# A change to a kernel

A Trainium2 kernel in raw Bass. Each change is traced through the code before it is run; then its result is given, and at the end why.

## The inputs

From the reference program:

~~~python
D_MODEL = 1024
BATCH = 1
SEQ = 256
DEPTH = 2
HEAD_DIM = 64
RWKV_W = D_MODEL // 4
RWKV_H = RWKV_W // HEAD_DIM
ATT_W = 3 * D_MODEL // 8
ATT_H = ATT_W // HEAD_DIM
GLA_W = D_MODEL - RWKV_W - ATT_W
GLA_H = GLA_W // HEAD_DIM
RWKV_DECAY_RANK = 32
RWKV_AAA_RANK = 32
RWKV_GATE_RANK = 64
RWKV_VRES_RANK = 16
RWKV_GN_EPS = 64e-5
GLA_GATE_RANK = 16
GLA_GATE_TAU = 16.0
GLA_CHUNK = 64
DILATED_BRANCHES = ((128, 1), (512, 4), (2048, 16))
ATT_BLOCK = 128
ROPE_THETA = 500000.0
ROPE_DIMS = HEAD_DIM // 4
FFN_DENSE = 2816
N_EXPERTS = 8
TOP_K = 2
FFN_EXPERT = 3584
RMS_EPS = 1e-5
NEG_INF = -1e30
RWKV_SPLITS = (RWKV_W, RWKV_W, RWKV_W, RWKV_DECAY_RANK, RWKV_AAA_RANK, RWKV_GATE_RANK)
ATT_SPLITS = (ATT_W, ATT_W, ATT_W)
GLA_SPLITS = (GLA_W, GLA_W, GLA_W, GLA_GATE_RANK, GLA_W)
RWKV_COLS = 3 * RWKV_W + RWKV_DECAY_RANK + RWKV_AAA_RANK + RWKV_GATE_RANK
ATT_COLS = 3 * ATT_W
GLA_COLS = 4 * GLA_W + GLA_GATE_RANK
IN_COLS = RWKV_COLS + ATT_COLS + GLA_COLS
~~~

The reference program's inputs, by name, type and shape:

~~~text
x: float32 [1, 256, 1024]
positions: int32 [1, 256]
mix_norm_g: float32 [2, 1024]
w_in: float32 [2, 1024, 3600]
rwkv_mu: float32 [2, 896]
rwkv_w0: float32 [2, 256]
rwkv_w2: float32 [2, 32, 256]
rwkv_a0: float32 [2, 256]
rwkv_a2: float32 [2, 32, 256]
rwkv_g2: float32 [2, 64, 256]
rwkv_k_k: float32 [2, 256]
rwkv_k_a: float32 [2, 256]
rwkv_r_k: float32 [2, 4, 64]
rwkv_ln_g: float32 [2, 256]
rwkv_ln_b: float32 [2, 256]
rwkv_v0: float32 [1, 256]
rwkv_v1: float32 [1, 256, 16]
rwkv_v2: float32 [1, 16, 256]
gla_gate_up: float32 [2, 16, 384]
gla_gate_b: float32 [2, 384]
gla_norm_g: float32 [2, 64]
w_out: float32 [2, 1024, 1024]
ffn_norm_g: float32 [2, 1024]
ffn_w_gate: float32 [1, 1024, 2816]
ffn_w_up: float32 [1, 1024, 2816]
ffn_w_down: float32 [1, 2816, 1024]
moe_router: float32 [1, 1024, 8]
moe_w_gate: float32 [1, 8, 1024, 3584]
moe_w_up: float32 [1, 8, 1024, 3584]
moe_w_down: float32 [1, 8, 3584, 1024]
final_norm_g: float32 [1024]
~~~

## The kernel

This version passes the check below. Parts that the changes do not touch are left out, as marked.

~~~python
from contextlib import ExitStack
import concourse.bass as bass
from concourse import mybir
F32 = mybir.dt.float32
I32 = mybir.dt.int32
ALU = mybir.AluOpType
ACT = mybir.ActivationFunctionType
AX = mybir.AxisListType
P = 128
D = 1024
KB = D // P
T = 256
NT = T // P
HD = 64
CH = 64
NCH = T // CH
RP, AP3, GP = 2, 3, 3
AW = GW = 384
FFN, FEXP, NE = 2816, 3584, 8
FT, ET = FFN // P, FEXP // P
NM = NE * ET
DECAY = 0.6065306597126334
RMS_EPS, GN_EPS = 1e-5, 64e-5
PI = 3.14159265358979
ROUND = 12582912.0
C1, C2, C3 = 6.28125, 1.9350051879882812e-03, 3.0198680390e-07
RING = 4
SLOT = 3072
CHUNKS = (("r0", "r1", "k0"), ("k1", "v0", "v1"), ("wag", "aq0", "aq1"), ("aq2", "ak0", "ak1"), ("ak2", "gd"),
          ("av",), ("gq0", "gq1", "gq2"), ("gk0", "gk1", "gk2"), ("gv",), ("og0", "og1", "og2"))
WIDTH = {"gd": 16, "av": AW, "gv": GW}
UNITS = (("r0", "r1"), ("k0", "k1"), ("v0", "v1"), ("wag",), ("aq0", "aq1"), ("aq2", "ak0"), ("ak1", "ak2"), ("gd",),
         ("av", 0), ("av", 1), ("gq0", "gq1"), ("gq2", "gk0"), ("gk1", "gk2"), ("gv", 0), ("gv", 1), ("og0", "og1"),
         ("og2",))
NU = len(UNITS)
CHUNK_OF, COL_OF, CHUNK_W = {}, {}, []
for _c, _tiles in enumerate(CHUNKS):
    _at = 0
    for _n in _tiles:
# ... lines 40 to 42 left out
LAST_UNIT = [max(u for u, unit in enumerate(UNITS) if any(n in CHUNKS[c] for n in unit)) for c in range(len(CHUNKS))]
OUT_K = (3, 3, 2)
NCI, NCO = len(CHUNKS), len(OUT_K)
LAYER_LOADS = (NCI + NCO + FT, NCI + NCO)
LAYER0 = (0, LAYER_LOADS[0])
MOE0 = sum(LAYER_LOADS)
assert MOE0 % RING == 0 and ET % RING == 0
PCOL, _at = {}, 0
for _n, _w in (("mix_g", 8), ("ffn_g", 8), ("mu", 7), ("w0", 2), ("a0", 2), ("kk", 2), ("ka", 2), ("rk", 2),
               ("lng", 2), ("lnb", 2), ("v0", 2), ("gb", 3), ("gn", 1), ("fin", 8)):
    PCOL[_n] = _at
    _at += _w
NPAR = _at
CCOL, _at = {}, 0
for _n, _w in (("ident", 128), ("ones", 128), ("strict", 128), ("incl", 128), ("lev", 6 * 128), ("rot", 128),
               ("blk", 128), ("lnw", 384), ("reset", 768), ("freq", 1), ("tri8", 64)):
    CCOL[_n] = _at
    _at += _w
NCON = _at
def constants():
    import numpy as np
    c = np.zeros((P, NCON), np.float32)
    def put(name, a):
        c[:a.shape[0], CCOL[name]:CCOL[name] + a.shape[1]] = a
    j, i = np.arange(P)[:, None], np.arange(P)[None, :]
    same = j // CH == i // CH
    put("ident", j == i)
    put("ones", np.ones((P, P)))
# ... lines 71 to 81 left out
        w += (qi >= kj) & (qi % dil == kj % dil) & (qi // dil - kj // dil <= window // dil)
    lw = np.where(w > 0, np.log(np.maximum(w, 1)), -1e30)
    put("lnw", np.concatenate([lw[:P, :P], lw[P:, :]], axis=1))
    put("reset", np.broadcast_to((np.arange(768) % CH != 0)[None, :], (P, 768)))
    half = 8
    inv = np.float32(500000.0) ** (-np.arange(half, dtype=np.float32) / np.float32(half))
    f = np.zeros((P, 1), np.float32)
    for p in range(P):
        if p % HD < 16:
            f[p] = inv[p % 8]
    put("freq", f)
    e = np.arange(8)
    put("tri8", np.broadcast_to((e[None, :] < e[:, None]).reshape(1, 64), (P, 64)))
    return c
def build_trunk(nc, xT, pos, con, par, lora, small, v1, router, w_in, w_out, w_ffn, w_moe, out):
    with ExitStack() as ctx:
        def sb(name, shape, dt=F32):
            return ctx.enter_context(nc.sbuf_tensor(name, shape, dt))
        sems = {}
        def S(name):
            if name not in sems:
                sems[name] = ctx.enter_context(nc.semaphore(name))
            return sems[name]
        ring = sb("ring", [P, RING, SLOT])
        hT = sb("hT", [P, KB, T])
        uT = sb("uT", [P, KB, T])
# ... lines 108 to 121 left out
        ypad = sb("ypad", [P, 7, T + 1])
        ym = sb("ym", [P, 7, T])
        aqk = sb("aqk", [P, 6, T])
        av = sb("av", [P, NT, AW])
        gqk = sb("gqk", [P, 6, T])
# ... lines 127 to 129 left out
        tw = sb("tw", [P, T])
# ... lines 131 to 142 left out
        tokm = sb("tokm", [P, 4, NT, 256])
        MT = sb("MT", [P, 2, 4, P])
        X = sb("X", [P, 2, 4, P])
        Y = sb("Y", [P, 2, 4, P])
        T1 = sb("T1", [P, 2, 4, P])
        ML = sb("ML", [P, 2, 4, P])
        wt = sb("wt", [P, RP, T])
        st = sb("st", [P, GP, P])
        bank = [ctx.enter_context(nc.psum_tensor(f"bank{i}", [P, 512], F32)) for i in range(8)]
        L_, Li, cs = tmpA, tmpB, tmpC
        nv, c0, uu = tmpA, tmpB, kk
        gE = MT[:, :, :, :].rearrange("p a b c -> p (a b c)")[:, 0:768]
# ... lines 155 to 157 left out
        gM = ML[:, :, :, :].rearrange("p a b c -> p (a b c)")[:, 0:768]
        ktok = tokm[:, :, :, :].rearrange("p a b c -> p (a b c)")[:, 0:768].rearrange("p (t c) -> p t c", t=NT)
        gatt = ym[:, :, :].rearrange("p a b -> p (a b)")[:, 0:1536].rearrange("p (g m c) -> p g m c", g=2, m=6)
        sc = ypad[:, :, :].rearrange("p a b -> p (a b)")[:, 0:768].rearrange("p (b c) -> p b c", b=2)
        pt = ypad[:, :, :].rearrange("p a b -> p (a b)")[:, 768:1536].rearrange("p (b c) -> p b c", b=2)
        lgc = sb("lgc", [P, GP, NCH])
        mxn = sb("mxn", [P, 2, NT])
        den = sb("den", [P, 2, NT])
        rden = sb("rden", [P, 2, NT])
        sil = gE[:, 0:512].rearrange("p (b t) -> p b t", b=2)
        hac = gEi[:, 0:512].rearrange("p (b t) -> p b t", b=2)
        hraw = gS[:, 0:512].rearrange("p (b t) -> p b t", b=2)
        comb = ym[:, :, :].rearrange("p a b -> p (a b)")
        combB = sb("combB", [P, NE, T])
        rt = sb("rt", [P, NT, 5, 64])
        cT = sb("cT", [NE, T])
        def C(name, n=P, at=0):
            return cst[:, CCOL[name] + at:CCOL[name] + at + n]
        def PR(l, name, i=0):
            a = PCOL[name] + i
            return prm[:, l, a:a + 1]
        ident, ones, blk = C("ident"), C("ones"), C("blk")
        def flat(a):
            return a[:, :, :].rearrange("p a b -> p (a b)")
        def loaded(eng, j):
            eng.wait_ge(S(f"slot{j % RING}_loaded"), 16 * (j // RING + 1))
        def wslot(j, w):
            return ring[:, j % RING, 0:KB * w].rearrange("p (k c) -> p k c", k=KB)
        def gu_slot(s):
            return ring[:, s, 0:2 * D].rearrange("p (m k c) -> p m k c", m=2, k=KB)
        def dn_slot(s):
            return ring[:, s, 2 * D:3 * D].rearrange("p (k c) -> p k c", k=KB)
        pb, bs = bank[0:2], bank
# ... lines 191 to 193 left out
        def _(sp):
            sp.dma_start(hT[:, :, :], xT).then_inc(S("x_loaded"), 16)
            sp.dma_start(cst[:, :], con).then_inc(S("par_loaded"), 16)
            sp.dma_start(prm[:, :, :], par).then_inc(S("par_loaded"), 16)
            sp.dma_start(lor[:, :, :], lora).then_inc(S("par_loaded"), 16)
            sp.dma_start(sml[:, :, :], small).then_inc(S("par_loaded"), 16)
            sp.dma_start(v1s[:, :, :], v1).then_inc(S("par_loaded"), 16)
            sp.dma_start(rts[:, :, :], router).then_inc(S("par_loaded"), 16)
            def used(j):
                l = 0 if j < LAYER0[1] else 1
                i = j - LAYER0[l]
                if i < NCI:
                    sp.wait_ge(S("proj_done"), l * NU + LAST_UNIT[i] + 1)
                elif i < NCI + NCO:
                    sp.wait_ge(S("wout_used"), l * NCO + i - NCI + 1)
                else:
                    sp.wait_ge(S("down_done"), i - NCI - NCO + 1)
            def load(j, src, n):
                if j >= RING:
                    used(j - RING)
                sp.dma_start(ring[:, j % RING, 0:n], src).then_inc(S(f"slot{j % RING}_loaded"), 16)
            for l in range(2):
                at = 0
                for c in range(NCI):
                    load(LAYER0[l] + c, w_in[l, :, at:at + KB * CHUNK_W[c]], KB * CHUNK_W[c])
                    at += KB * CHUNK_W[c]
                at = 0
                for c in range(NCO):
                    load(LAYER0[l] + NCI + c, w_out[l, :, at:at + OUT_K[c] * D], OUT_K[c] * D)
                    at += OUT_K[c] * D
                if l == 0:
                    first = NCI + NCO
                    for c in range(RING):
                        load(first + c, w_ffn[c], SLOT)
                    with sp.Fori(0, FT // RING - 1) as it:
                        for s in range(RING):
                            sl = (first + s) % RING
                            sp.wait_ge(S("down_done"), it * RING + (s + 1))
                            sp.dma_start(ring[:, sl, :],
                                         w_ffn[bass.ds(it * RING + (RING + s), 1)].rearrange("a p n -> p (a n)"))\
                              .then_inc(S(f"slot{sl}_loaded"), 16)
                    for c in range(FT // RING * RING, FT):
                        load(first + c, w_ffn[c], SLOT)
            for c in range(RING):
                load(MOE0 + c, w_moe[c], SLOT)
            with sp.Fori(0, NM // RING - 1) as it:
                for s in range(RING):
                    sp.wait_ge(S("down_done"), it * RING + (FT + s + 1))
                    sp.dma_start(ring[:, s, :], w_moe[bass.ds(it * RING + (RING + s), 1)].rearrange("a p n -> p (a n)"))\
                      .then_inc(S(f"slot{s}_loaded"), 16)
            sp.wait_ge(S("final_ready"), 1)
            sp.dma_start(out, uT[:, :, :]).then_inc(S("stored"), 16)
            sp.wait_ge(S("stored"), 16)
        @block.gpsimd
        def _(pool):
            pool.dma_start(tmpA[:, 0, :].bitcast(I32), pos.partition_broadcast(P)).then_inc(S("pos_loaded"), 16)
            pool.wait_ge(S("par_loaded"), 96)
            for l in range(2):
                for lev in range(1, 6):
                    for g in range(2):
                        if lev == 1:
                            pool.wait_ge(S("mt_ready"), 2 * l + g + 1)
                        else:
                            pool.wait_ge(S("t1_done"), l * 10 + (lev - 2) * 2 + g + 1)
                        for m in range(4):
                            last = nc.gpsimd.tensor_tensor(ML[:, g, m, :], MT[:, g, m, :], C("lev", P, lev * P),
                                                           ALU.mult)
                        last.then_inc(S("level_part"), 1)
        @block.tensor
        def _(pe):
            mm = nc.tensor.matmul
            def norm(n):
                pe.wait_ge(S("sq_ready"), n + 1)
                for k in range(KB):
                    last = mm(bank[7][:, 0:T], ones, uT[:, k, :], start=(k == 0), stop=(k == KB - 1))
                last.then_inc(S("norm_summed"), 1)
# ... lines 270 to 295 left out
            def lora_up(l):
                pe.wait_ge(S("tw_ready"), l + 1)
                for b, (lo, hi) in ((2, (0, 32)), (3, (32, 64)), (4, (64, 128))):
                    for p in range(RP):
                        last = mm(bank[b][:, p * T:(p + 1) * T], lor[lo:hi, l, p * P:(p + 1) * P], tw[lo:hi, :],
                                  start=True, stop=True)
                    last.then_inc(S("lora_done"), 1)
# ... lines 303 to 312 left out
            def head_sum(sig, val, done, b, src, n=512):
                pe.wait_ge(S(sig), val)
                mm(bank[b][:, 0:n], blk, src, start=True, stop=True).then_inc(S(done), 1)
# ... lines 316 to 339 left out
            def level0(l):
                for g in range(2):
                    pe.wait_ge(S("y0_ready"), 2 * l + g + 1)
                    pe.wait_ge(S("tok_taken"), 4 * l + 4)
                    for m in range(4):
                        last = nc.tensor.transpose(bank[4 + g][:, m * P:(m + 1) * P], T1[:, g, m, :], ident)
                    last.then_inc(S("m0_done"), 1)
# ... lines 347 to 426 left out
            def group_norm(l):
                head_sum("ro_taken", l + 1, "mean_done", 2, flat(tmpC))
                head_sum("cen_ready", l + 1, "var_done", 3, flat(tmpB))
# ... lines 430 to 472 left out
            def gla(l):
# ... lines 474 to 518 left out
                mm(bank[2][:, :], blk, gS[:, 0:512], start=True, stop=True)
                mm(bank[3][:, 0:T], blk, gS[:, 512:768], start=True, stop=True).then_inc(S("gvar_done"), 1)
            def out_projection(l):
                pe.wait_ge(S("gmix_ready"), l + 1)
# ... lines 523 to 525 left out
                for c in range(NCO):
# ... lines 527 to 535 left out
                    last.then_inc(S("wout_used"), 1)
            def gate_up(slot, par):
                w = gu_slot(slot)
                for m in range(2):
                    for k in range(KB):
                        last = mm(bank[4 + par][:, m * T:(m + 1) * T], w[:, m, k, :], uT[:, k, :], start=(k == 0),
                                  stop=(k == KB - 1))
                last.then_inc(S("gate_up_done"), 1)
            def down(slot, par, first):
                w = dn_slot(slot)
                for m in range(KB):
                    last = mm(bank[m // 2][:, (m % 2) * T:(m % 2 + 1) * T], w[:, m, :], hac[:, par, :],
                              start=(first and m % 2 == 0), stop=False, skip_group_check=True)
                last.then_inc(S("down_done"), 1)
            def channel_mixer(n_chunks, load0, base):
                def gu(c, slot):
                    pe.wait_ge(S(f"slot{slot}_loaded"), 16 * ((load0 + c) // RING + 1) if isinstance(c, int) else c)
                first_slot = load0 % RING
                body = (n_chunks - 1) // RING * RING
                def step_gu(c, s, static):
                    slot = (first_slot + s) % RING
                    wrap = (first_slot + s) // RING
                    turn = (c - s) // RING if static else None
                    return slot, wrap, turn
                loaded(pe, load0)
                pe.wait_ge(S("act_ready"), base) if base else None
                gate_up(first_slot, 0)
                loaded(pe, load0 + 1)
                gate_up((first_slot + 1) % RING, 1)
                pe.wait_ge(S("act_ready"), base + 1)
                down(first_slot, 0, True)
                rounds = (n_chunks - 2) // RING
                def pair(gc, s, slot_load_value):
                    sg = (first_slot + 2 + s) % RING
                    sd = (first_slot + 1 + s) % RING
                    pe.wait_ge(S(f"slot{sg}_loaded"), slot_load_value)
                    pe.wait_ge(S("act_ready"), gc + (base - 1))
                    gate_up(sg, s % 2)
                    pe.wait_ge(S("act_ready"), gc + base)
                    down(sd, (s + 1) % 2, False)
                with pe.Fori(0, rounds) as it:
                    for s in range(RING):
                        n0 = (load0 + 2 + s) // RING + 1
                        pair(it * RING + (2 + s), s, (it + n0) * 16)
                for gc in range(2 + rounds * RING, n_chunks):
                    s = (gc - 2) % RING
                    pair(gc, s, 16 * ((load0 + gc) // RING + 1))
                pe.wait_ge(S("act_ready"), base + n_chunks)
                down((first_slot + n_chunks - 1) % RING, (n_chunks - 1) % 2, False)
            def route():
                pe.wait_ge(S("u_ready"), 4)
                for t in range(NT):
                    for k in range(KB):
                        last = mm(bank[6][:, t * NE:(t + 1) * NE], uT[:, k, t * P:(t + 1) * P], rts[:, k, :],
                                  start=(k == 0), stop=(k == KB - 1))
                last.then_inc(S("logits_done"), 1)
                pe.wait_ge(S("comb_ready"), 1)
                for t in range(NT):
                    last = nc.tensor.transpose(bank[7][0:NE, t * P:(t + 1) * P], rt[:, t, 4, 0:NE], ident)
                last.then_inc(S("combT_done"), 1)
                pe.wait_ge(S("combT_taken"), 1)
                for e in range(NE):
                    if e >= 2:
                        pe.wait_ge(S("combB_taken"), e - 1)
                    mm(bank[6 + e % 2][:, 0:T], ident[0:NE, e:e + 1].to_broadcast([NE, P]), cT[:, :], start=True,
                       stop=True).then_inc(S("combB_done"), 1)
            ym_r = ym
            pe.wait_ge(S("par_loaded"), 96)
            for l in range(2):
                norm(2 * l)
                for u in range(7):
                    project(l, u)
                lora_up(l)
                if l == 1:
                    value_residual()
                project(l, 7)
                project(l, 8)
                pe.wait_ge(S("sw_ready"), l + 1)
                head_sum("kk2_ready", l + 1, "kksum_done", 2, flat(tmpA))
# ... lines 615 to 632 left out
                for h in range(6):
                    if h < 5:
                        scores(l, h + 1)
                    attend(l, h)
                gla(l)
                out_projection(l)
                norm(2 * l + 1)
                if l == 0:
                    pe.wait_ge(S("u_ready"), 2)
                    channel_mixer(FT, NCI + NCO, 0)
                else:
                    route()
                    channel_mixer(NM, MOE0, FT)
            norm(4)
        @block.scalar
        def _(act):
            a = nc.scalar.activation
            chain = [0]
            def link(ins):
                chain[0] += 1
                ins.then_inc(S("act_step"), 1)
                act.wait_ge(S("act_step"), chain[0])
            def norm_std(n):
                act.wait_ge(S("norm_summed"), n + 1)
                a(std[:, :], bank[7][:, 0:T], ACT.Sqrt, scale=1.0 / D, bias=epsr[:, 0:1]).then_inc(S("std_ready"), 1)
            def take(l, u):
                unit = UNITS[u]
# ... lines 660 to 675 left out
                else:
                    dst, src = og[:, 2 * (u - 15):2 * (u - 15) + n, :], two
                a(dst, src, ACT.Copy).then_inc(S("proj_taken"), 1)
            act.wait_ge(S("par_loaded"), 96)
            act.wait_ge(S("eps_set"), 1)
# ... lines 681 to 683 left out
            for l in range(2):
# ... lines 685 to 689 left out
                a(tw[0:32, :], ym[0:32, 6, :], ACT.Tanh)
                a(tw[32:64, :], ym[32:64, 6, :], ACT.Copy).then_inc(S("tw_ready"), 1)
                for u in range(4, 7):
                    take(l, u)
# ... lines 694 to 712 left out
                a(flat(At), flat(sw), ACT.Exp, scale=-DECAY)
                a(flat(Kt), flat(tmpC), ACT.Exp, scale=DECAY).then_inc(S("decay_ready"), 1)
                for u in range(9, NU):
                    take(l, u)
# ... lines 717 to 728 left out
                act.wait_ge(S("nv_done"), l + 1)
                a(flat(nv), bank[4][:, :], ACT.Copy).then_inc(S("nv_taken"), 1)
                act.wait_ge(S("wt_done"), l + 1)
                a(flat(wt), bank[5][:, :], ACT.Copy).then_inc(S("wt_taken"), 1)
                act.wait_ge(S("c_done"), l + 1)
                a(flat(c0), bank[4][:, :], ACT.Copy).then_inc(S("c_taken"), 1)
                act.wait_ge(S("ro_done"), l + 1)
                a(flat(tmpC), bank[5][:, :], ACT.Copy).then_inc(S("ro_taken"), 1)
                act.wait_ge(S("var_done"), l + 1)
                a(flat(tmpA), bank[3][:, :], ACT.Sqrt, scale=1.0 / HD, bias=epsr[:, 1:2]).then_inc(S("gn_std"), 1)
                for h in range(6):
                    i = l * 6 + h
# ... lines 741 to 747 left out
                    if h >= 2:
                        act.wait_ge(S("ao_done"), i - 1)
                    a(pt[:, h % 2, :], bank[6][:, 0:384], ACT.Copy).then_inc(S("pt_taken"), 1)
                    if h % 2:
                        act.wait_ge(S("ao_done"), i + 1)
                        a(mixT[:, RP + h // 2, :], bank[7][:, 0:T], ACT.Copy).then_inc(S("ao_taken"), 1)
                act.wait_ge(S("gabs_ready"), l + 1)
                link(a(gS[:, :], gE[:, :], ACT.Exp, scale=-1.0))
                a(gS[:, :], gS[:, :], ACT.Ln, bias=1.0).then_inc(S("gln_ready"), 1)
                act.wait_ge(S("gcs_ready"), l + 1)
                a(gE[:, :], gM[:, :], ACT.Exp, scale=1.0 / 16)
                a(gEi[:, :], gM[:, :], ACT.Exp, scale=-1.0 / 16).then_inc(S("gdecay_ready"), 1)
                a(gU[:, :], og[:, :, :].rearrange("p a t -> p (a t)"), ACT.Silu).then_inc(S("og_ready"), 1)
                act.wait_ge(S("ktok_done"), l + 1)
                for t in range(NT):
                    last = a(ktok[:, t, :], bank[6 + t][:, 0:384], ACT.Copy)
                last.then_inc(S("ktok_taken"), 1)
                act.wait_ge(S("gvar_done"), l + 1)
                a(gE[:, 0:512], bank[2][:, :], ACT.Sqrt, scale=1.0 / HD, bias=epsr[:, 0:1])
                a(gE[:, 512:768], bank[3][:, 0:T], ACT.Sqrt, scale=1.0 / HD, bias=epsr[:, 0:1])\
                    .then_inc(S("gstd_ready"), 1)
                norm_std(2 * l + 1)
                def silu(c, par, guard=True):
                    act.wait_ge(S("gate_up_done"), c + 1)
                    if guard:
                        act.wait_ge(S("act_ready"), c - 1)
                    a(sil[:, par, :], bank[4 + par][:, 0:T], ACT.Silu).then_inc(S("silu_done"), 1)
                base, n = (0, FT) if l == 0 else (FT, NM)
                if l == 1:
                    act.wait_ge(S("logit_max"), 1)
                    for t in range(NT):
                        last = a(rt[:, t, 1, 0:NE], rt[:, t, 0, 0:NE], ACT.Exp, bias=rt[:, t, 3, 8:9])
                    last.then_inc(S("logit_exp"), 1)
                for c in range(2):
                    silu(base + c, c, base > 0)
                with act.Fori(0, (n - 2) // RING) as it:
                    for s in range(RING):
                        silu(it * RING + (base + 2 + s), s % 2)
                for c in range(2 + (n - 2) // RING * RING, n):
                    silu(base + c, c % 2)
            norm_std(4)
        @block.vector
        def _(dve):
            v = nc.vector
            tt, stt, ts = v.tensor_tensor, v.scalar_tensor_tensor, v.tensor_scalar
            chain = [0]
            def link(ins):
                chain[0] += 1
                ins.then_inc(S("dve_step"), 1)
                dve.wait_ge(S("dve_step"), chain[0])
            def tell(ins, name, val):
                ins.then_inc(S(name), 1)
                dve.wait_ge(S(name), val)
            def square(n):
                v.tensor_tensor(flat(uT), flat(hT), flat(hT), ALU.mult).then_inc(S("sq_ready"), 1)
            def scale_rows(n, g, l):
                dve.wait_ge(S("std_ready"), n + 1)
                link(v.reciprocal(rstd[:, :], std[:, :]))
                for k in range(KB):
                    last = stt(uT[:, k, :], hT[:, k, :], PR(l, g, k), rstd[:, :], ALU.mult, ALU.mult)
                return last
# ... lines 809 to 834 left out
            for l in range(2):
# ... lines 836 to 860 left out
                link(v.tensor_tensor_scan(flat(tmpC), C("reset", 512), flat(sw), 0.0, ALU.mult, ALU.add))
# ... lines 862 to 990 left out
                link(tt(gE[:, :], gE[:, :], gU[:, :], ALU.max))
                ts(gM[:, :], gU[:, :], 0.0, None, ALU.min).then_inc(S("gabs_ready"), 1)
                dve.wait_ge(S("gln_ready"), l + 1)
                link(tt(gS[:, :], gM[:, :], gS[:, :], ALU.subtract))
                v.tensor_tensor_scan(gM[:, :], C("reset", 768), gS[:, :], 0.0, ALU.mult, ALU.add)\
# ... lines 996 to 1030 left out
                stt(mixT[:, 5:8, :].rearrange("p a t -> p (a t)"), gEi[:, :], PR(l, "gn"), gU[:, :], ALU.mult,
                    ALU.mult).then_inc(S("gmix_ready"), 1)
                def add_residual(name, val):
                    dve.wait_ge(S(name), val)
                    for b in range(4):
                        x = hT[:, 2 * b:2 * b + 2, :].rearrange("p a t -> p (a t)")
                        last = tt(x, bank[b][:, :], x, ALU.add)
                    link(last)
                add_residual("wout_used", NCO * (l + 1))
                square(2 * l + 1)
                tell(scale_rows(2 * l + 1, "ffn_g", l), "u_ready", 2 * l + 2)
                def times_up(c, par, e=None, guard=True):
                    dve.wait_ge(S("silu_done"), c + 1)
                    if guard:
                        dve.wait_ge(S("down_done"), c - 1)
                    up = bank[4 + par][:, T:2 * T]
                    if l == 0:
                        tt(hac[:, par, :], up, sil[:, par, :], ALU.mult).then_inc(S("act_ready"), 1)
                    else:
                        tt(hraw[:, par, :], up, sil[:, par, :], ALU.mult).then_inc(S("raw_ready"), 1)
                        dve.wait_ge(S("raw_ready"), c - (FT - 1))
                        tt(hac[:, par, :], hraw[:, par, :], combB[:, e, :], ALU.mult).then_inc(S("act_ready"), 1)
                if l == 0:
                    for c in range(2):
                        times_up(c, c, guard=False)
                    with dve.Fori(0, (FT - 2) // RING) as it:
                        for s in range(RING):
                            times_up(it * RING + (2 + s), s % 2)
                    for c in range(2 + (FT - 2) // RING * RING, FT):
                        times_up(c, c % 2)
                    add_residual("down_done", FT)
                    square(2)
                else:
                    dve.wait_ge(S("logits_done"), 1)
                    for t in range(NT):
                        lg, ex, w8 = rt[:, t, 0, 0:NE], rt[:, t, 1, 0:NE], rt[:, t, 4, 0:NE]
                        link(v.tensor_copy(lg, bank[6][:, t * NE:(t + 1) * NE]))
                        link(v.tensor_reduce(rt[:, t, 3, 8:9], lg, AX.X, ALU.max, negate=True))
                        other = lg.unsqueeze(1).to_broadcast([P, NE, NE])
                        own = lg.unsqueeze(2).to_broadcast([P, NE, NE])
                        gt = rt[:, t, 2, :].rearrange("p (a b) -> p a b", a=NE)
                        eq = rt[:, t, 3, :].rearrange("p (a b) -> p a b", a=NE)
                        link(tt(gt, other, own, ALU.is_gt))
                        link(v.tensor_reduce(w8, gt, AX.X, ALU.add))
                        link(tt(gt, other, own, ALU.is_equal))
                        link(tt(gt, gt, C("tri8", 64).rearrange("p (a b) -> p a b", a=NE), ALU.mult))
                        link(v.tensor_reduce(rt[:, t, 4, 8:16], gt, AX.X, ALU.add))
                        link(tt(w8, w8, rt[:, t, 4, 8:16], ALU.add))
                        last = ts(w8, w8, 2.0, None, ALU.is_lt)
                        link(last)
                    v.memset(rt[:, 0, 2, 0:1], 0.0).then_inc(S("logit_max"), 1)
                    dve.wait_ge(S("logit_exp"), 1)
                    for t in range(NT):
                        w8 = rt[:, t, 4, 0:NE]
                        link(tt(w8, w8, rt[:, t, 1, 0:NE], ALU.mult))
                        link(v.tensor_reduce(rt[:, t, 4, 8:9], w8, AX.X, ALU.add))
                        link(v.reciprocal(rt[:, t, 4, 8:9], rt[:, t, 4, 8:9]))
                        last = ts(w8, w8, rt[:, t, 4, 8:9], None, ALU.mult)
                    last.then_inc(S("comb_ready"), 1)
                    dve.wait_ge(S("combT_done"), 1)
                    v.tensor_copy(cT[:, :], bank[7][0:NE, 0:T]).then_inc(S("combT_taken"), 1)
                    for e in range(NE):
                        dve.wait_ge(S("combB_done"), e + 1)
                        v.tensor_copy(combB[:, e, :], bank[6 + e % 2][:, 0:T]).then_inc(S("combB_taken"), 1)
                    dve.wait_ge(S("combB_taken"), NE)
                    with dve.Fori(0, NE) as e:
                        with dve.Fori(0, ET // RING) as it:
                            for s in range(RING):
                                times_up(e * ET + it * RING + (FT + s), s % 2, bass.ds(e, 1))
                    add_residual("down_done", FT + NM)
                    square(4)
            scale_rows(4, "fin", 0).then_inc(S("final_ready"), 1)
def kernel(**inputs):
    import numpy as np
    import concourse.bacc as bacc
    from concourse.bass_utils import run_bass_kernel_spmd as run
    a = {k: np.asarray(x) for k, x in inputs.items()}
    def cols(x):
        return np.swapaxes(x.reshape(x.shape[:-1] + (-1, P)), -1, -2)
    def rows(x):
        return x.reshape((-1, P) + x.shape[1:]).transpose(1, 0, 2)
    par = np.concatenate([
        cols(a["mix_norm_g"]), cols(a["ffn_norm_g"]), cols(a["rwkv_mu"]), cols(a["rwkv_w0"]), cols(a["rwkv_a0"]),
        cols(a["rwkv_k_k"]), cols(a["rwkv_k_a"]), cols(a["rwkv_r_k"].reshape(2, -1)), cols(a["rwkv_ln_g"]),
        cols(a["rwkv_ln_b"]), cols(np.concatenate([a["rwkv_v0"], a["rwkv_v0"]])), cols(a["gla_gate_b"]),
        cols(np.concatenate([a["gla_norm_g"], a["gla_norm_g"]], axis=1)),
        cols(np.stack([a["final_norm_g"], a["final_norm_g"]]))], axis=2).transpose(1, 0, 2)
    lora = np.concatenate([a["rwkv_w2"], a["rwkv_a2"], a["rwkv_g2"]], axis=1).transpose(1, 0, 2)
    small = np.stack([np.concatenate([a["rwkv_v2"][0], a["gla_gate_up"][l]], axis=1) for l in range(2)], axis=1)
    start = {"wag": 768, "av": 1664, "gv": 2816, "gd": 3200}
    for n, at in (("r", 0), ("k", 256), ("v", 512), ("aq", 896), ("ak", 1280), ("gq", 2048), ("gk", 2432),
                  ("og", 3216)):
        for i in range(3):
            start[f"{n}{i}"] = at + i * P
    w_in = np.stack([np.concatenate([rows(np.concatenate(
        [a["w_in"][l][:, start[n]:start[n] + WIDTH.get(n, P)] for n in tiles], axis=1)).reshape(P, -1)
        for tiles in CHUNKS], axis=1) for l in range(2)])
    w_out = np.stack([rows(a["w_out"][l]).reshape(P, -1) for l in range(2)])
    def mixer(g, u, d):
        n, _, f = g.shape
        gu = [x.reshape(n, KB, P, f // P, P).transpose(0, 3, 2, 1, 4).reshape(n * f // P, P, D) for x in (g, u)]
        return np.concatenate(gu + [d.reshape(n * f // P, P, D)], axis=2)
    arrays = {
        "in_x": rows(a["x"][0].T), "in_pos": a["positions"].reshape(-1), "in_const": constants(), "in_par": par,
        "in_lora": lora, "in_small": small, "in_v1": rows(a["rwkv_v1"][0]), "in_router": rows(a["moe_router"][0]),
        "in_w_in": w_in, "in_w_out": w_out,
        "in_ffn": mixer(a["ffn_w_gate"], a["ffn_w_up"], a["ffn_w_down"]),
        "in_moe": mixer(a["moe_w_gate"][0], a["moe_w_up"][0], a["moe_w_down"][0]),
    }
    arrays = {k: np.ascontiguousarray(x) for k, x in arrays.items()}
    nc = bacc.Bacc("TRN2", target_bir_lowering=False, num_devices=1)
    args = [nc.dram_tensor(k, x.shape, mybir.dt.from_np(x.dtype), kind="ExternalInput").ap()
            for k, x in arrays.items()]
    out = nc.dram_tensor("out_0", (P, KB, T), F32, kind="ExternalOutput").ap()
    build_trunk(nc, *args, out)
    r = run(nc, [arrays], core_ids=[0])
    o = r.results[0]["out_0"]
    return o.transpose(2, 1, 0).reshape(1, T, D)
~~~

## The check

Each version is built for the chip and then run in the instruction-level simulator with its race detector on. The run must end, and the outputs must be finite and agree with the reference within bounds. A version can fail by a data race, a semaphore race, a deadlock, NaN or inf, wrong values, a read of memory that it has not written, or a refusal by the build. The simulator fills memory that was never written with NaN and refuses most reads of bytes that still belong to an earlier tile.

## Change 1, to the kernel above

~~~diff
--- before.py
+++ after.py
@@ -24,6 +24,7 @@
 PI = 3.14159265358979
 ROUND = 12582912.0
 C1, C2, C3 = 6.28125, 1.9350051879882812e-03, 3.0198680390e-07
+CAP = 96
 RING = 4
 SLOT = 3072
 CHUNKS = (("r0", "r1", "k0"), ("k1", "v0", "v1"), ("wag", "aq0", "aq1"), ("aq2", "ak0", "ak1"), ("ak2", "gd"),
@@ -55,7 +56,8 @@
 NPAR = _at
 CCOL, _at = {}, 0
 for _n, _w in (("ident", 128), ("ones", 128), ("strict", 128), ("incl", 128), ("lev", 6 * 128), ("rot", 128),
-               ("blk", 128), ("lnw", 384), ("reset", 768), ("freq", 1), ("tri8", 64)):
+               ("blk", 128), ("lnw", 384), ("reset", 768), ("freq", 1), ("tri8", 64), ("before", 128),
+               ("slot", CAP)):
     CCOL[_n] = _at
     _at += _w
 NCON = _at
@@ -91,6 +93,8 @@
             f[p] = inv[p % 8]
     put("freq", f)
     e = np.arange(8)
+    put("before", j < i)
+    put("slot", np.broadcast_to(np.arange(CAP)[None, :], (P, CAP)))
     put("tri8", np.broadcast_to((e[None, :] < e[:, None]).reshape(1, 64), (P, 64)))
     return c
 def build_trunk(nc, xT, pos, con, par, lora, small, v1, router, w_in, w_out, w_ffn, w_moe, out):
@@ -167,10 +171,26 @@
         sil = gE[:, 0:512].rearrange("p (b t) -> p b t", b=2)
         hac = gEi[:, 0:512].rearrange("p (b t) -> p b t", b=2)
         hraw = gS[:, 0:512].rearrange("p (b t) -> p b t", b=2)
-        comb = ym[:, :, :].rearrange("p a b -> p (a b)")
+        rt = sb("rt", [P, NT, 2, 64])
+        lgt = sb("lgt", [P, NT, NE])
+        sel = sb("sel", [P, NT, NE])
+        posn = sb("posn", [P, NT, NE])
+        nmax = sb("nmax", [P, NT])
+        rsum = sb("rsum", [P, NT])
+        count = sb("count", [P, 1])
+        countI = sb("countI", [P, 1], I32)
+        cT = tw[0:NE, :]
         combB = sb("combB", [P, NE, T])
-        rt = sb("rt", [P, NT, 5, 64])
-        cT = sb("cT", [NE, T])
+        gT = combB
+        xg = aqk[:, :, :].rearrange("p a b -> p (a b)")[:, 0:KB * CAP].rearrange("p (k s) -> p k s", k=KB)
+        ycol = aqk[:, :, :].rearrange("p a b -> p (a b)")[:, 768:768 + KB * CAP].rearrange("p (k s) -> p k s", k=KB)
+        yrow = X[:, :, :, :].rearrange("p a b c -> p (a b c)")
+        utok = tokm[:, :, :, :].rearrange("p a b c -> p (a b c)").rearrange("p (t c) -> p t c", t=NT)
+        pick = gqk[:, :, :].rearrange("p a b -> p (a b)").rearrange("p (t e s) -> p t e s", t=NT, e=NE)
+        pickw = ypad[:, :, :].rearrange("p a b -> p (a b)")[:, 0:NT * NE * CAP]\
+            .rearrange("p (t e s) -> p t e s", t=NT, e=NE)
+        silg = gE[:, 0:2 * CAP].rearrange("p (b t) -> p b t", b=2)
+        hacg = gE[:, 256:256 + 2 * CAP].rearrange("p (b t) -> p b t", b=2)
         def C(name, n=P, at=0):
             return cst[:, CCOL[name] + at:CCOL[name] + at + n]
         def PR(l, name, i=0):
@@ -589,9 +609,17 @@
                         last = mm(bank[6][:, t * NE:(t + 1) * NE], uT[:, k, t * P:(t + 1) * P], rts[:, k, :],
                                   start=(k == 0), stop=(k == KB - 1))
                 last.then_inc(S("logits_done"), 1)
+                pe.wait_ge(S("sel_ready"), 1)
+                mm(bank[7][:, 0:NE], C("before"), sel[:, 0, :], start=True, stop=True)
+                mm(bank[7][:, NE:2 * NE], ones, sel[:, 0, :], start=True, stop=False)
+                mm(bank[7][:, NE:2 * NE], C("before"), sel[:, 1, :], start=False, stop=True)
+                mm(bank[7][:, 2 * NE:3 * NE], ones, sel[:, 0, :], start=True, stop=False)
+                mm(bank[7][:, 2 * NE:3 * NE], ones, sel[:, 1, :], start=False, stop=True)\
+                    .then_inc(S("queues_done"), 1)
+            def spread_weights():
                 pe.wait_ge(S("comb_ready"), 1)
                 for t in range(NT):
-                    last = nc.tensor.transpose(bank[7][0:NE, t * P:(t + 1) * P], rt[:, t, 4, 0:NE], ident)
+                    last = nc.tensor.transpose(bank[7][0:NE, t * P:(t + 1) * P], lgt[:, t, :], ident)
                 last.then_inc(S("combT_done"), 1)
                 pe.wait_ge(S("combT_taken"), 1)
                 for e in range(NE):
@@ -599,6 +627,67 @@
                         pe.wait_ge(S("combB_taken"), e - 1)
                     mm(bank[6 + e % 2][:, 0:T], ident[0:NE, e:e + 1].to_broadcast([NE, P]), cT[:, :], start=True,
                        stop=True).then_inc(S("combB_done"), 1)
+            def gathered_experts():
+                for t in range(NT):
+                    for k in range(KB):
+                        last = nc.tensor.transpose(bank[2 * t + k // 4][:, (k % 4) * P:(k % 4 + 1) * P],
+                                                   uT[:, k, t * P:(t + 1) * P], ident)
+                    last.then_inc(S("utok_done"), 1)
+                for e in range(NE):
+                    pe.wait_ge(S("pick_ready"), e + 1)
+                    if e >= 2:
+                        pe.wait_ge(S("gt_taken"), e - 1)
+                    for t in range(NT):
+                        last = nc.tensor.transpose(bank[6 + e % 2][0:CAP, t * P:(t + 1) * P], pickw[:, t, e, :], ident)
+                    last.then_inc(S("gt_done"), 1)
+                pe.wait_ge(S("utok_taken"), NT)
+                pe.wait_ge(S("gt_taken"), NE)
+                def gate_up_g(slot, par):
+                    w = gu_slot(slot)
+                    for m in range(2):
+                        for k in range(KB):
+                            last = mm(bank[4 + par][:, m * CAP:(m + 1) * CAP], w[:, m, k, :], xg[:, k, :],
+                                      start=(k == 0), stop=(k == KB - 1))
+                    last.then_inc(S("gate_up_done"), 1)
+                def down_g(slot, par, first):
+                    w = dn_slot(slot)
+                    for m in range(KB):
+                        last = mm(bank[6 + m // 4][:, (m % 4) * CAP:(m % 4 + 1) * CAP], w[:, m, :], hacg[:, par, :],
+                                  start=(first and m % 4 == 0), stop=False, skip_group_check=True)
+                    last.then_inc(S("down_done"), 1)
+                with pe.Fori(0, NE) as e:
+                    for k in range(KB):
+                        for t in range(NT):
+                            last = mm(bank[k // 4][:, (k % 4) * CAP:(k % 4 + 1) * CAP],
+                                      utok[:, t, k * P:(k + 1) * P],
+                                      pick[:, t, bass.ds(e, 1), :].rearrange("p a s -> p (a s)"), start=(t == 0),
+                                      stop=(t == NT - 1))
+                        if k % 4 == 3:
+                            last.then_inc(S("gather_done"), 1)
+                    pe.wait_ge(S("xg_first"), e + 1)
+                    pe.wait_ge(S("xg_second"), e + 1)
+                    for c in range(ET + 1):
+                        if c < ET:
+                            pe.wait_ge(S(f"slot{c % RING}_loaded"),
+                                       e * (16 * ET // RING) + 16 * ((MOE0 + c) // RING + 1))
+                            pe.wait_ge(S("act_ready"), e * ET + (FT + c - 1))
+                            gate_up_g(c % RING, c % 2)
+                        if c:
+                            pe.wait_ge(S("act_ready"), e * ET + (FT + c))
+                            down_g((c - 1) % RING, (c - 1) % 2, c == 1)
+                    pe.wait_ge(S("ycol_ready"), e * 2 + 2)
+                    for k in range(KB):
+                        last = nc.tensor.transpose(bank[2 + k // 4][0:CAP, (k % 4) * P:(k % 4 + 1) * P],
+                                                   ycol[:, k, :], ident)
+                        if k % 4 == 3:
+                            last.then_inc(S("yrow_done"), 1)
+                    pe.wait_ge(S("yrow_ready"), e * 2 + 2)
+                    for k in range(KB):
+                        last = mm(bank[k // 2][:, (k % 2) * T:(k % 2 + 1) * T], yrow[0:CAP, k * P:(k + 1) * P],
+                                  gT[0:CAP, bass.ds(e, 1), :].rearrange("p a t -> p (a t)"), start=True, stop=True)
+                        if k % 2:
+                            last.then_inc(S("scatter_done"), 1)
+                    pe.wait_ge(S("h_added"), e * 4 + 2)
             ym_r = ym
             pe.wait_ge(S("par_loaded"), 96)
             for l in range(2):
@@ -642,7 +731,13 @@
                     channel_mixer(FT, NCI + NCO, 0)
                 else:
                     route()
-                    channel_mixer(NM, MOE0, FT)
+                    pe.wait_ge(S("count_ready"), 1)
+                    most = pe.value_load(countI[0:1, 0:1], min_val=0, max_val=T)
+                    with pe.If(most < CAP + 1):
+                        gathered_experts()
+                    with pe.Else():
+                        spread_weights()
+                        channel_mixer(NM, MOE0, FT)
             norm(4)
         @block.scalar
         def _(act):
@@ -772,19 +867,45 @@
                     if guard:
                         act.wait_ge(S("act_ready"), c - 1)
                     a(sil[:, par, :], bank[4 + par][:, 0:T], ACT.Silu).then_inc(S("silu_done"), 1)
-                base, n = (0, FT) if l == 0 else (FT, NM)
-                if l == 1:
-                    act.wait_ge(S("logit_max"), 1)
-                    for t in range(NT):
-                        last = a(rt[:, t, 1, 0:NE], rt[:, t, 0, 0:NE], ACT.Exp, bias=rt[:, t, 3, 8:9])
-                    last.then_inc(S("logit_exp"), 1)
-                for c in range(2):
-                    silu(base + c, c, base > 0)
-                with act.Fori(0, (n - 2) // RING) as it:
-                    for s in range(RING):
-                        silu(it * RING + (base + 2 + s), s % 2)
-                for c in range(2 + (n - 2) // RING * RING, n):
-                    silu(base + c, c % 2)
+                def all_tokens(base, n):
+                    for c in range(2):
+                        silu(base + c, c, base > 0)
+                    with act.Fori(0, (n - 2) // RING) as it:
+                        for s in range(RING):
+                            silu(it * RING + (base + 2 + s), s % 2)
+                    for c in range(2 + (n - 2) // RING * RING, n):
+                        silu(base + c, c % 2)
+                if l == 0:
+                    all_tokens(0, FT)
+            act.wait_ge(S("logit_max"), 1)
+            for t in range(NT):
+                last = a(lgt[:, t, :], lgt[:, t, :], ACT.Exp, bias=nmax[:, t:t + 1])
+            last.then_inc(S("logit_exp"), 1)
+            act.wait_ge(S("count_ready"), 1)
+            most = act.value_load(countI[0:1, 0:1], min_val=0, max_val=T)
+            with act.If(most < CAP + 1):
+                for t in range(NT):
+                    act.wait_ge(S("utok_done"), t + 1)
+                    for b in range(2):
+                        last = a(utok[:, t, b * 512:(b + 1) * 512], bank[2 * t + b][:, :], ACT.Copy)
+                    last.then_inc(S("utok_taken"), 1)
+                for e in range(NE):
+                    act.wait_ge(S("gt_done"), e + 1)
+                    a(gT[0:CAP, e, :], bank[6 + e % 2][0:CAP, 0:T], ACT.Copy).then_inc(S("gt_taken"), 1)
+                with act.Fori(0, NE) as e:
+                    act.wait_ge(S("gather_done"), e * 2 + 1)
+                    a(xg[:, 0:4, :].rearrange("p k s -> p (k s)"), bank[0][:, 0:4 * CAP], ACT.Copy)\
+                        .then_inc(S("xg_first"), 1)
+                    for c in range(ET):
+                        act.wait_ge(S("gate_up_done"), e * ET + (FT + c + 1))
+                        act.wait_ge(S("act_ready"), e * ET + (FT + c - 1))
+                        a(silg[:, c % 2, :], bank[4 + c % 2][:, 0:CAP], ACT.Silu).then_inc(S("silu_done"), 1)
+                    act.wait_ge(S("down_done"), e * ET + (FT + ET))
+                    for b in range(2):
+                        a(ycol[:, 4 * b:4 * b + 4, :].rearrange("p k s -> p (k s)"), bank[6 + b][:, 0:4 * CAP],
+                          ACT.Copy).then_inc(S("ycol_ready"), 1)
+            with act.Else():
+                all_tokens(FT, NM)
             norm_std(4)
         @block.vector
         def _(dve):
@@ -1060,45 +1181,82 @@
                         times_up(c, c % 2)
                     add_residual("down_done", FT)
                     square(2)
-                else:
-                    dve.wait_ge(S("logits_done"), 1)
+            dve.wait_ge(S("logits_done"), 1)
+            for t in range(NT):
+                lg, first = lgt[:, t, :], sel[:, t, :]
+                link(v.tensor_copy(lg, bank[6][:, t * NE:(t + 1) * NE]))
+                v.tensor_reduce(nmax[:, t:t + 1], lg, AX.X, ALU.max, negate=True)
+                other = lg.unsqueeze(1).to_broadcast([P, NE, NE])
+                own = lg.unsqueeze(2).to_broadcast([P, NE, NE])
+                gt = rt[:, t, 0, :].rearrange("p (a b) -> p a b", a=NE)
+                eq = rt[:, t, 1, :].rearrange("p (a b) -> p a b", a=NE)
+                tt(gt, other, own, ALU.is_gt)
+                link(tt(eq, other, own, ALU.is_equal))
+                link(tt(eq, eq, C("tri8", 64).rearrange("p (a b) -> p a b", a=NE), ALU.mult))
+                link(tt(gt, gt, eq, ALU.add))
+                link(v.tensor_reduce(first, gt, AX.X, ALU.add))
+                link(ts(first, first, 2.0, None, ALU.is_lt))
+            v.memset(count[:, :], 0.0).then_inc(S("sel_ready"), 1)
+            dve.wait_ge(S("sel_ready"), 1)
+            v.memset(st[:, :, 0:1], 0.0).then_inc(S("logit_max"), 1)
+            dve.wait_ge(S("queues_done"), 1)
+            v.tensor_reduce(count[:, :], bank[7][:, 2 * NE:3 * NE], AX.X, ALU.max)
+            link(v.tensor_copy(posn[:, :, :].rearrange("p t e -> p (t e)"), bank[7][:, 0:2 * NE]))
+            v.tensor_copy(countI[:, :], count[:, :]).then_inc(S("count_ready"), 1)
+            dve.wait_ge(S("logit_exp"), 1)
+            for t in range(NT):
+                w8 = lgt[:, t, :]
+                link(tt(w8, w8, sel[:, t, :], ALU.mult))
+                link(v.tensor_reduce(rsum[:, t:t + 1], w8, AX.X, ALU.add))
+                link(v.reciprocal(rsum[:, t:t + 1], rsum[:, t:t + 1]))
+                last = ts(w8, w8, rsum[:, t:t + 1], None, ALU.mult)
+            tell(last, "comb_ready", 1)
+            dve.wait_ge(S("count_ready"), 1)
+            most = dve.value_load(countI[0:1, 0:1], min_val=0, max_val=T)
+            with dve.If(most < CAP + 1):
+                for e in range(NE):
                     for t in range(NT):
-                        lg, ex, w8 = rt[:, t, 0, 0:NE], rt[:, t, 1, 0:NE], rt[:, t, 4, 0:NE]
-                        link(v.tensor_copy(lg, bank[6][:, t * NE:(t + 1) * NE]))
-                        link(v.tensor_reduce(rt[:, t, 3, 8:9], lg, AX.X, ALU.max, negate=True))
-                        other = lg.unsqueeze(1).to_broadcast([P, NE, NE])
-                        own = lg.unsqueeze(2).to_broadcast([P, NE, NE])
-                        gt = rt[:, t, 2, :].rearrange("p (a b) -> p a b", a=NE)
-                        eq = rt[:, t, 3, :].rearrange("p (a b) -> p a b", a=NE)
-                        link(tt(gt, other, own, ALU.is_gt))
-                        link(v.tensor_reduce(w8, gt, AX.X, ALU.add))
-                        link(tt(gt, other, own, ALU.is_equal))
-                        link(tt(gt, gt, C("tri8", 64).rearrange("p (a b) -> p a b", a=NE), ALU.mult))
-                        link(v.tensor_reduce(rt[:, t, 4, 8:16], gt, AX.X, ALU.add))
-                        link(tt(w8, w8, rt[:, t, 4, 8:16], ALU.add))
-                        last = ts(w8, w8, 2.0, None, ALU.is_lt)
-                        link(last)
-                    v.memset(rt[:, 0, 2, 0:1], 0.0).then_inc(S("logit_max"), 1)
-                    dve.wait_ge(S("logit_exp"), 1)
-                    for t in range(NT):
-                        w8 = rt[:, t, 4, 0:NE]
-                        link(tt(w8, w8, rt[:, t, 1, 0:NE], ALU.mult))
-                        link(v.tensor_reduce(rt[:, t, 4, 8:9], w8, AX.X, ALU.add))
-                        link(v.reciprocal(rt[:, t, 4, 8:9], rt[:, t, 4, 8:9]))
-                        last = ts(w8, w8, rt[:, t, 4, 8:9], None, ALU.mult)
-                    last.then_inc(S("comb_ready"), 1)
-                    dve.wait_ge(S("combT_done"), 1)
-                    v.tensor_copy(cT[:, :], bank[7][0:NE, 0:T]).then_inc(S("combT_taken"), 1)
-                    for e in range(NE):
-                        dve.wait_ge(S("combB_done"), e + 1)
-                        v.tensor_copy(combB[:, e, :], bank[6 + e % 2][:, 0:T]).then_inc(S("combB_taken"), 1)
-                    dve.wait_ge(S("combB_taken"), NE)
-                    with dve.Fori(0, NE) as e:
-                        with dve.Fori(0, ET // RING) as it:
-                            for s in range(RING):
-                                times_up(e * ET + it * RING + (FT + s), s % 2, bass.ds(e, 1))
-                    add_residual("down_done", FT + NM)
-                    square(4)
+                        ts(pick[:, t, e, :], C("slot", CAP), posn[:, t, e:e + 1], sel[:, t, e:e + 1], ALU.is_equal,
+                           ALU.mult)
+                        last = ts(pickw[:, t, e, :], C("slot", CAP), posn[:, t, e:e + 1], lgt[:, t, e:e + 1],
+                                  ALU.is_equal, ALU.mult)
+                    last.then_inc(S("pick_ready"), 1)
+                with dve.Fori(0, NE) as e:
+                    dve.wait_ge(S("gather_done"), e * 2 + 2)
+                    v.tensor_copy(xg[:, 4:8, :].rearrange("p k s -> p (k s)"), bank[1][:, 0:4 * CAP])\
+                        .then_inc(S("xg_second"), 1)
+                    for c in range(ET):
+                        dve.wait_ge(S("silu_done"), e * ET + (FT + c + 1))
+                        dve.wait_ge(S("down_done"), e * ET + (FT + c - 1))
+                        tt(hacg[:, c % 2, :], bank[4 + c % 2][:, CAP:2 * CAP], silg[:, c % 2, :], ALU.mult)\
+                            .then_inc(S("act_ready"), 1)
+                    for b in range(2):
+                        dve.wait_ge(S("yrow_done"), e * 2 + (b + 1))
+                        v.tensor_copy(yrow[0:CAP, b * 512:(b + 1) * 512], bank[2 + b][0:CAP, :])\
+                            .then_inc(S("yrow_ready"), 1)
+                    for b in range(4):
+                        dve.wait_ge(S("scatter_done"), e * 4 + (b + 1))
+                        x = hT[:, 2 * b:2 * b + 2, :].rearrange("p a t -> p (a t)")
+                        tt(x, bank[b][:, :], x, ALU.add).then_inc(S("h_added"), 1)
+                dve.wait_ge(S("h_added"), 4 * NE)
+            with dve.Else():
+                dve.wait_ge(S("combT_done"), 1)
+                v.tensor_copy(cT[:, :], bank[7][0:NE, 0:T]).then_inc(S("combT_taken"), 1)
+                for e in range(NE):
+                    dve.wait_ge(S("combB_done"), e + 1)
+                    v.tensor_copy(combB[:, e, :], bank[6 + e % 2][:, 0:T]).then_inc(S("combB_taken"), 1)
+                dve.wait_ge(S("combB_taken"), NE)
+                with dve.Fori(0, NE) as e:
+                    with dve.Fori(0, ET // RING) as it:
+                        for s in range(RING):
+                            times_up(e * ET + it * RING + (FT + s), s % 2, bass.ds(e, 1))
+                dve.wait_ge(S("down_done"), FT + NM)
+                for b in range(4):
+                    x = hT[:, 2 * b:2 * b + 2, :].rearrange("p a t -> p (a t)")
+                    last = tt(x, bank[b][:, :], x, ALU.add)
+                last.then_inc(S("h_general"), 1)
+                dve.wait_ge(S("h_general"), 1)
+            square(4)
             scale_rows(4, "fin", 0).then_inc(S("final_ready"), 1)
 def kernel(**inputs):
     import numpy as np
~~~

### Trace

**1. Hunks, in order.**
- `CAP = 96`; CCOL gains `before` (128) and `slot` (96), each with a `put`.
- Buffers: `rt` shrinks to [P,2,2,64], and `cT` becomes `tw[0:NE,:]`. New are `lgt`, `sel`, `posn`, `nmax`, `rsum`, `count`, `countI`. Views: `gT`=combB, `xg`/`ycol` in aqk, `yrow` in X, `utok` in tokm, `pick` in gqk, `pickw` in ypad, `silg`/`hacg` in gE.
- PE: queue counts in bank 7, `spread_weights`, `gathered_experts` (banks 0-7), and a branch on `most`.
- ACT: `all_tokens`, Exp in place on `lgt`, and a branch with utok, gT, xg, silg and ycol copies.
- DVE: routing moved after the layer loop, then pick building, the expert loop and the general branch ending in `h_general`; `square(4)` comes after both.

**2. Sizes and space.** `pick` needs 2·8·96=1536 = 6·256. `pickw` needs 1536 of 7·257=1799. `xg` and `ycol` take 768 each, together 1536. `yrow` has 2·4·128=1024, and `utok` 4·2·256=2048=2·1024. `hacg` ends at 448 of 768. Per partition, `rt` loses 1536 B and `cT` 1024 B; constants add 896 B and the small tiles about 216 B. SBUF use falls.

**3. Are positions and routing right?** `before[j,i]` is j<i, so `mm(..., C("before"), sel[:, 0, :])` counts earlier selected tokens. The t=1 columns add `ones` on `sel[:,0]`, and columns 16:24 are totals. Each accumulation group closes before the next `start=True`, so clearing the bank's bits harms nothing. Some lines of `constants` are hidden, so a rebinding of `j` or `i` there cannot be examined.
If the maximum is at most 96, every position lies in slots 0..95. `pickw` multiplies by the normalised `lgt`, already zeroed by `sel`, so unselected tokens give nothing.

**4. Do the routing operations race?** `nmax` and `gt` are issued without a link, but linked operations follow; VectorE is strict FIFO and the later `link` covers them. Can ACT overwrite `lgt` during comparisons? `logit_max` comes after `dve.wait_ge(S("sel_ready"), 1)`, whose increment follows the linked `sel`. DVE resumes on `lgt` after `logit_exp`. `count` is reduced before the linked `posn` copy, and only then is `countI` written with `count_ready`. All three branching engines wait for that before `value_load`.

**5. Old contents of aliases.** DVE writes gqk and ypad only after `wout_used`, which follows PE's attention and GLA reads. ACT writes tokm after `utok_done`, from PE beyond `gla`. X and gE are reused after `gmix_ready` and the projection. The hidden alias lines may place gU, gS or gEi on X, but their last use there precedes `yrow`; the gathered branch does not use those names.

**6. Preparation banks.** The utok transposes use banks 0,1 then 2,3; DVE's residual reads ended before `u_ready` 4. ACT reads banks 0,1 only after `utok_done` 1, while PE writes 2,3. The gt transposes alternate banks 6 and 7: e=2 waits `gt_taken` 1, e=7 waits 6. Logits and queue reads of those banks ended before `count_ready`. PE closes with `utok_taken` 2 and `gt_taken` 8.

**7. Expert loop, e=0.** Gather finishes bank 0, gives `gather_done` 1, and ACT copies `xg[:,0:4]` as PE fills bank 1; DVE takes bank 1 at 2. Separate `xg_first` and `xg_second` order the reads.
With FT=22: c=0 waits slot 0 at 16·(48//4+1)=208 and `act_ready` 21. ACT needs `gate_up_done` 23, DVE `silu_done` 23. At c=1 gate-up waits 22, then down 0 waits 23. At c=2 gate-up waits 23, so bank 4 has been read by both engines. `hacg` for c=2 waits `down_done` 23, which is down 0. At c=28 only down 27 remains, waiting `act_ready` 50.
Banks 6 and 7 get `start` at m=0 and m=4 of c==1 only. That clears each bank's bits, other columns overwrite, and later chunks add.

**8. Middle and last trips.** For e=3, slot 0 expects 3·112+208=544, which is 84/4=21 further loads beyond 13, or 34·16. For e=7, the final down is 22+224=246, matching SP's total demand because its loop still waits on `down_done` in chunk order. No ring slot is starved.

**9. Output of an expert.** ACT reads banks 6,7 at `down_done` 50 for e=0; PE waits `ycol_ready` 2. Transposes give [96,128] blocks in banks 2 and 3; DVE copies bank 2 while PE writes bank 3. Scatter waits `yrow_ready` 2, with K=96 on both operands, `yrow[0:CAP]` and `gT[0:CAP]`, both fully written. Each half bank is one complete matmul, so its second `start` only clears bits.

**10. Does `h_added` at e*4+2 leave banks 2,3 exposed?** It frees only banks 0,1, which the next gather uses. Banks 2,3 are next written after `ycol_ready` of e+1. That depends on downs, which depend on `act_ready` from DVE operations issued after all four adds. DVE's FIFO therefore puts the adds first. The same chain, returning through `scatter_done`, covers the next read-modify-write of hT. `dve.wait_ge(S("h_added"), 4 * NE)` guards `square(4)`.

**11. Could xg, ycol or yrow be overwritten early?** The next xg write waits for a later gather. Matmuls complete in program order per the Trainium skill's tensor engine page, so expert e's reads are finished. `ycol` waits on later downs, and `yrow` on later transposes.

**12. General branch.** `cT`, `combT_done` and `combB` keep their waits; `l` remains 1, so `times_up` takes the expert form. The removed `add_residual` held a link; `h_general` supplies its wait, keeping `dve_step` counts free of the runtime branch. Both branches leave bank 7 idle before `norm(4)`: either ycol copies or combB copies are done.

**13. Operand legality.** PSUM accesses are by PE, ACT and DVE only, writes are fp32, and outputs stay at or below 512 columns. The hac multiply has one PSUM input. Two pointer scalars share fp32. Dynamic `bass.ds(e, 1)` slices on PE stay inside their middle dimension. The Trainium skill does not say how the builder handles `If`, so that remains a small uncertainty.

**14. Weighing.** No fault follows from the printed lines. The riskiest new access is the rewrite of banks 2,3 by the yrow transposes after only a partial `h_added` wait, closed by `pe.wait_ge(S("ycol_ready"), e * 2 + 2)` through DVE order. The forecast is a pass, with doubt left for the hidden constant lines and the branch construct.

Verdict before the run: it passes the check (chance of passing: 80 in 100).

### Result

The version passed the check.

## Why change 1 passed

A near version deadlocked:

~~~text
DeadlockException: Deadlock detected!
simulate(): machine quiescent with 37 timeline(s) still parked — deadlock:
  Core 0: PE waits for ACT, ACT waits for PE.
  The program has branches, so an instruction said to be still to come may never run.
  Core 0: PE is stuck at I-2379 (Matmult, kernel.py:655): ycol_ready (Sem203) is 0 and must be >= 2. ACT I-4016 (Activation, kernel.py:908) would add 1, but comes 77 instructions after I-3888, where ACT is stuck; 1 more instruction would add to it.
  Cor
~~~

From that version to this one:

~~~diff
--- before.py
+++ after.py
@@ -657,5 +657,4 @@
                     last.then_inc(S("down_done"), 1)
                 with pe.Fori(0, NE) as e:
-                    pe.wait_ge(S("h_added"), e * 4 + 0 + 2)
                     for k in range(KB):
                         for t in range(NT):
@@ -676,9 +675,6 @@
                         if c:
                             pe.wait_ge(S("act_ready"), e * ET + (FT + c))
-                            if c == 1:
-                                pe.wait_ge(S("ycol_ready"), e * 2 + 2)
                             down_g((c - 1) % RING, (c - 1) % 2, c == 1)
-                    pe.wait_ge(S("ycol_ready"), e * 2 + 4)
-                    pe.wait_ge(S("h_added"), e * 4 + 4)
+                    pe.wait_ge(S("ycol_ready"), e * 2 + 2)
                     for k in range(KB):
                         last = nc.tensor.transpose(bank[2 + k // 4][0:CAP, (k % 4) * P:(k % 4 + 1) * P],
@@ -692,4 +688,5 @@
                         if k % 2:
                             last.then_inc(S("scatter_done"), 1)
+                    pe.wait_ge(S("h_added"), e * 4 + 2)
             ym_r = ym
             pe.wait_ge(S("par_loaded"), 96)
@@ -1225,8 +1222,4 @@
                                   ALU.is_equal, ALU.mult)
                     last.then_inc(S("pick_ready"), 1)
-                v.memset(st[:, 0, 0:1], 0.0).then_inc(S("h_added"), 1)
-                v.memset(st[:, 0, 1:2], 0.0).then_inc(S("h_added"), 1)
-                v.memset(st[:, 0, 2:3], 0.0).then_inc(S("h_added"), 1)
-                v.memset(st[:, 0, 3:4], 0.0).then_inc(S("h_added"), 1)
                 with dve.Fori(0, NE) as e:
                     dve.wait_ge(S("gather_done"), e * 2 + 2)
@@ -1246,5 +1239,5 @@
                         x = hT[:, 2 * b:2 * b + 2, :].rearrange("p a t -> p (a t)")
                         tt(x, bank[b][:, :], x, ALU.add).then_inc(S("h_added"), 1)
-                dve.wait_ge(S("h_added"), 4 * NE + 4)
+                dve.wait_ge(S("h_added"), 4 * NE)
             with dve.Else():
                 dve.wait_ge(S("combT_done"), 1)
~~~

The tightest place is the hand-over of banks 6 and 7 from PE to ACT and back. PE accumulates 28 chunks there. ACT copies them to `ycol` only after `down_done` reaches `e * ET + (FT + ET)`, which is 50 for e=0. The next expert's first `down_g` must not clear them before ACT has read. One line serves the way back: `pe.wait_ge(S("ycol_ready"), e * 2 + 2)`, placed after the chunk loop. By then all 28 downs are issued, so ACT's two copies can run and raise the count to 2. Every later down stands behind that wait in PE's order.

The near version waited for `e * 2 + 2` at `c == 1`, before the first down, and for `e * 2 + 4` after the chunk loop. For e=0 the first of these needs 2. The message shows the value 0 and that only two instructions would add to it; in the code both are ACT's copies to `ycol`, still to come. They need all 28 downs, and PE was held before the first. ACT was likely parked on chunk 2's `gate_up_done`; the message does not name that wait. The memsets primed `h_added`, but the diff shows nothing that primed `ycol_ready`.

The rule comes from the code and the message: a wait may not stand before work that its own increment needs.

Bank 2 and 3 reuse is closed by VectorE's FIFO: `xg_second` for e+1 is issued after all four adds.

On a chip. No chip run of this version is shown, and a pass in the simulator leaves that open.

The trace in hindsight. The forecast was right. Steps 7, 9 and 10 decided it: 28 downs first, then `ycol_ready` 2, then the partial `h_added` wait closed by DVE order. No step says that the `ycol_ready` wait also guards banks 6 and 7 against the next expert's first down.

Step 8 is false in "22+224=246, matching SP's total demand": SP's loop has 55 trips and its largest wait is 54·4+22+4 = 242; 246 is the last down.

Step 3 rested on left-out lines of `constants`, and step 5 on left-out alias lines. The pass settles that the build accepts the `If` of step 13. The near run stuck inside the gathered branch, so this one likely took it too; the general branch of step 12 is likely not run.

To carry over. When a per-expert loop hands accumulation banks to another engine, check for the first trip, with nothing primed, that each wait stands after all the work its increment needs and before the banks are written again.
